# A change to a kernel

A Trainium2 kernel in Tile for eight cores. Each change is traced through the code before it is run; then its result is given, and at the end why.

## The inputs

From the reference program:

~~~python
D_MODEL = 1024
BATCH = 1
SEQ = 1024
DEPTH = 1
N_META = 16
GRID_W = 64
EPS = 1e-6
MLA_HEADS = 8
MLA_NOPE = 128
MLA_ROPE = 64
MLA_V = 128
MLA_Q_RANK = 256
MLA_KV_RANK = 256
MLA_WIDTH = MLA_HEADS * MLA_V
ROPE_BASE = 10000.0
Q_BLOCK = 128
NA_HEADS = 16
NA_HEAD_DIM = 64
NA_WIDTH = NA_HEADS * NA_HEAD_DIM
NA_WIN_R = 8
NA_WIN_C = 16
D_INNER = MLA_WIDTH + NA_WIDTH
IN_SIZES = (MLA_Q_RANK, MLA_KV_RANK, MLA_ROPE, MLA_WIDTH, NA_WIDTH, NA_WIDTH, NA_WIDTH, NA_WIDTH)
D_IN_PROJ = sum(IN_SIZES)
kernel_name = "hybrid_mla_neighbourhood_attention_encoder_layer"
_drawn_inputs = setup_float32
def setup_float32(seed: int = 0) -> dict:
    key = jax.random.key(0)
    ks = jax.random.split(key, 20)
    f32 = jnp.float32
    def nrm(k, shape, scale):
        return jax.random.normal(k, shape, f32) * scale
    def gain(k, shape):
        return 1.0 + 0.05 * jax.random.normal(k, shape, f32)
    return {
        "x": jax.random.normal(ks[0], (BATCH, SEQ, D_MODEL), f32),
        "meta_tokens": nrm(ks[1], (N_META, D_MODEL), 1.0),
        "norm_w": gain(ks[2], (DEPTH, D_MODEL)),
        "w_in": nrm(ks[3], (DEPTH, D_MODEL, D_IN_PROJ), D_MODEL ** -0.5),
        "q_lat_norm_w": gain(ks[4], (DEPTH, MLA_Q_RANK)),
        "kv_lat_norm_w": gain(ks[5], (DEPTH, MLA_KV_RANK)),
        "w_uq": nrm(ks[6], (DEPTH, MLA_Q_RANK, MLA_HEADS * (MLA_NOPE + MLA_ROPE)), MLA_Q_RANK ** -0.5),
        "w_ukv": nrm(ks[7], (DEPTH, MLA_KV_RANK, MLA_HEADS * (MLA_NOPE + MLA_V)), MLA_KV_RANK ** -0.5),
        "mla_qn_w": gain(ks[8], (DEPTH, MLA_NOPE)),
        "mla_qpe_w": gain(ks[9], (DEPTH, MLA_ROPE)),
        "mla_kn_w": gain(ks[10], (DEPTH, MLA_NOPE)),
        "mla_kpe_w": gain(ks[11], (DEPTH, MLA_ROPE)),
        "na_q_norm_w": gain(ks[12], (DEPTH, NA_HEAD_DIM)),
        "na_k_norm_w": gain(ks[13], (DEPTH, NA_HEAD_DIM)),
        "na_rel_bias": nrm(ks[14], (DEPTH, NA_HEADS, 2 * NA_WIN_R - 1, 2 * NA_WIN_C - 1), 0.5),
        "na_meta_bias": nrm(ks[15], (DEPTH, NA_HEADS, N_META), 0.5),
        "w_out": nrm(ks[16], (DEPTH, D_INNER, D_MODEL), D_INNER ** -0.5),
    }
def setup_float32(seed=0):
    import zlib
    import numpy as np
    out = dict(_drawn_inputs(seed))
    spreads = {}
    factors = {'norm_w': 7.907,
     'q_lat_norm_w': 8.0,
     'kv_lat_norm_w': 8.0,
     'mla_qn_w': 8.0,
     'mla_qpe_w': 8.0,
     'mla_kn_w': 8.0,
     'mla_kpe_w': 8.0,
     'na_q_norm_w': 8.0,
     'na_k_norm_w': 8.0,
     'na_meta_bias': 5.907}
    for name, (base, spread) in spreads.items():
        noise = np.random.default_rng([zlib.crc32(name.encode()), seed]).standard_normal(out[name].shape)
        drawn = base * np.exp(spread * noise) if base else spread * noise
        out[name] = jnp.asarray(drawn.astype(out[name].dtype))
    for name, factor in factors.items():
        out[name] = (out[name] * factor).astype(out[name].dtype)
    return out
def setup_inputs():
    return {k: jnp.asarray(v).astype(jnp.bfloat16) for k, v in setup_float32(0).items()}
~~~

## The kernel

This version passes the check below. Parts that the changes do not touch are left out, as marked.

~~~python
import numpy as np
import ml_dtypes
import concourse.bass as bass
from concourse import mybir
from concourse import replica_groups as RG
from contextlib import ExitStack
ALU = mybir.AluOpType
AF = mybir.ActivationFunctionType
AX = mybir.AxisListType
BF = mybir.dt.bfloat16
FH = mybir.dt.float16
F32 = mybir.dt.float32
EPS = 1e-6
ALL = [list(range(8))]
# ... lines 15 to 23 left out
def _tables():
# ... lines 25 to 29 left out
    ident = np.eye(128)
# ... lines 31 to 42 left out
    rope_m = np.zeros((128, 128), np.float32)
    rope_m[0:16] = rope[0:16]
    const = np.concatenate([b(ident), ident.astype(np.float16).view(ml_dtypes.bfloat16), b(mask), b(anti_p),
                            rope_m.view(ml_dtypes.bfloat16)], 1)
    return rope, np.ascontiguousarray(const).view(np.float32)
def kernel(tc, ins, outs):
    nc = tc.nc
    w_in, w_out = ins["w_in"], ins["w_out"]
    out = outs[0]
    rope_np, const_np = _tables()
    rope_d = nc.inline_tensor(rope_np, name="rope_tab")
    const_d = nc.inline_tensor(const_np, name="const_tab")
    sdma, gdma, adma = nc.sync.dma_start, nc.gpsimd.dma_start, nc.scalar.dma_start
    pid_s = nc.sync.partition_id()
    def bcast(src, n):
        return bass.AP(tensor=src.tensor, offset=src.offset, ap=[[0, 128], [1, n]])
    def row(src):
        return src.rearrange("(a b) -> a b", a=1)
# ... lines 61 to 66 stand in the diff
        def T(shape, dt, name):
            return cp.tile(shape, dt, name=name)
        def S(shape=(128, 512)):
            return sp_.tile(list(shape), F32, name="s")
        def O(shape):
            return op_.tile(list(shape), F32, name="o")
        def TP(dt):
            return tpp.tile([128, 8, 128], dt, name="tp")
        def after(first, then):
            tc.add_manual_dep(then.ins, first.ins.name,
                              mybir.DependencyInfo(mybir.DependencyClass.Sync, mybir.DependencyReason.DATA))
        E = mybir.EngineType
        manual = tc.manual_schedule(engines={E.PE, E.DVE, E.Activation, E.Pool, E.SP})
        manual.__enter__()
        x_own = T([128, 1024], BF, "x_own")
        sdma(out=x_own[:], in_=ins["x"][0])
        const_f = T([128, 384], F32, "const")
        adma(out=const_f[:], in_=const_d[:])
        const = const_f[:].bitcast(BF)
        ident = const[:, 0:128]
        identh = const[:, 128:256].bitcast(FH)
        mask = const[:, 256:320]
        anti = const[0:64, 320:512]
        rope_m = const[0:16, 512:768].bitcast(F32).unsqueeze(1)
        nw8 = T([8, 128], BF, "nw8")
        sdma(out=nw8[:], in_=ins["norm_w"][0].rearrange("(k p) -> k p", p=128))
        wl = T([128, 8, 576], BF, "wl")
        w_v = w_in[0].rearrange("(k p) c -> p k c", p=128)
        sdma(out=wl[:, 0:4, :], in_=w_v[:, 0:4, 0:576])
        vst = T([8, 128], BF, "vst")
        rst = T([30, 64], BF, "rst")
        nc.vector.memset(rst[:], 0.0)
        rel_v = ins["na_rel_bias"][0].rearrange("h r c -> (h r) c")
# ... lines 100 to 102 left out
        sdma(out=vst[0:2, :], in_=ins["q_lat_norm_w"][0].rearrange("(k p) -> k p", p=128))
        sdma(out=vst[2:4, :], in_=ins["kv_lat_norm_w"][0].rearrange("(k p) -> k p", p=128))
        rope_own = T([128, 1, 128], F32, "rope_own")
        sdma(out=rope_own[:, 0, :], in_=rope_d[bass.ds(pid_s * 128 + 16, 128), :])
        xm = T([16, 1024], BF, "xm")
        adma(out=xm[:], in_=ins["meta_tokens"][:])
        mb = T([128, 2, 16], BF, "mb")
        sdma(out=mb[:].rearrange("p a b -> p (a b)"), in_=bcast(ins["na_meta_bias"][0].rearrange("a b -> (a b)"), 32))
        wn = T([128, 8, 640], BF, "wn")
        offs = [1600, 2624, 3648, 576, 4672]
        for g in range(3):
            sdma(out=wn[:, :, g * 128:(g + 1) * 128], in_=w_v[:, :, bass.ds(pid_s * 128 + offs[g], 128)])
        wuq = T([128, 2, 192], BF, "wuq")
        wukv = T([128, 2, 256], BF, "wukv")
        rope_q = T([128, 8, 128], F32, "rope_q")
        late0 = [sdma(out=wuq[:], in_=ins["w_uq"][0].rearrange("(k p) c -> p k c", p=128)),
                 sdma(out=wukv[:], in_=ins["w_ukv"][0].rearrange("(k p) c -> p k c", p=128))]
        late1 = []
        for g in range(3, 5):
            late1.append(sdma(out=wn[:, :, g * 128:(g + 1) * 128], in_=w_v[:, :, bass.ds(pid_s * 128 + offs[g], 128)]))
        late1.append(sdma(out=rope_q[:], in_=rope_d[16:1040, :].rearrange("(t p) c -> p t c", p=128)))
        wo = T([128, 16, 1024], BF, "wo")
        wo_v = w_out[0].rearrange("(k p) c -> p k c", p=128)
        late2 = []
        for k in (0, 4, 8, 12):
            late2.append(sdma(out=wo[:, k:k + 4, :], in_=wo_v[:, k:k + 4, :]))
        gdma(out=vst[4:5, :], in_=row(ins["mla_qn_w"][0]))
        gdma(out=vst[5:6, :], in_=row(ins["mla_kn_w"][0]))
        for i, nm_ in ((6, "na_q_norm_w"), (7, "na_k_norm_w")):
            w_ = ins[nm_][0]
            gdma(out=vst[i:i + 1, :].rearrange("a (b c) -> a b c", b=2),
                 in_=bass.AP(tensor=w_.tensor, offset=w_.offset, ap=[[64, 1], [0, 2], [1, 64]]))
        pew = T([128, 2, 64], BF, "pew")
        gdma(out=pew[:, 1, :], in_=bcast(ins["mla_kpe_w"][0], 64))
        gdma(out=pew[:, 0, :], in_=bcast(ins["mla_qpe_w"][0], 64))
        mhalf = T([128, 16], F32, "mhalf")
        nc.vector.memset(mhalf[:], -0.5)
        NP = 4
        PNI = [T([128, 640], BF, f"pni{i}") for i in range(NP)]
        PNE = [T([128, 640], BF, f"pne{i}") for i in range(NP)]
        PM = [T([128, 1152], BF, f"pm{i}") for i in range(2)]
        Vm = T([128, 9, 129], BF, "Vm")
        qpe = T([128, 8, 128], FH, "qpe")
        rrel = T([64, 2, 16], BF, "rrel")
        lw = T([128, 5], F32, "lw")
        kTz = T([128, 2, 1040], FH, "kTz")
        Vna = T([128, 8, 2, 65], BF, "Vna")
        Vx = T([128, 5, 2, 65], BF, "Vx")
        gs = T([128, 8, 256], F32, "gs")
        qkn = T([128, 9, 256], FH, "qkn")
        jkn = [T([128, 4, 65], F32, f"jkn{i}") for i in range(2)]
        jkm = [T([128, 3, 129], F32, f"jkm{i}") for i in range(2)]
# ... lines 155 to 176 left out
        def eps_pow(dst, src, n, p=128):
# ... lines 178 to 180 left out
        sndh = T([128, 8, 128], FH, "sndh")
        hT = T([128, 8, 8, 128], FH, "hT")
        hm = T([128, 8, 16], FH, "hm")
# ... lines 184 to 210 left out
        h_ = h_norm(x_own[:], 128, ssq)
# ... lines 212 to 214 left out
        every = T([128, 8, 5, 128], FH, "every")
        msn = T([128, 5, 16], FH, "msn")
        with tc.collective(replica_groups=ALL, shared_outs=[hT[:], every[:]], sems=2) as cc:
            inc = cc.remote_dma_broadcast_einops(hT[:], sndh[:], remote_sem=cc.sems[0], repeat="R p a f -> S p R a f")
            cc.wait_inc(cc.sems[0], inc, acquire=[hT[:]])
# ... lines 220 to 224 left out
            wq2 = T([128, 2], F32, "wq2")
            nc.vector.tensor_scalar(wq2[:, 0:1], vec[:, 4:5], vec[:, 5:6], 128 * 192 ** -0.5, ALU.mult, ALU.mult)
            nc.vector.tensor_scalar(wq2[:, 1:2], vec[:, 6:7], vec[:, 7:8], 8.0, ALU.mult, ALU.mult)
            pewf = T([128, 2, 64], F32, "pewf")
            nc.vector.tensor_scalar(pewf[:, 0, :], pew[:, 0, :], 8 * 192 ** -0.5, None, ALU.mult)
            nc.vector.tensor_copy(pewf[:, 1, :], pew[:, 1, :])
            def rope_w(dst, tab, w, n):
                p = tab.shape[0]
                nc.vector.tensor_tensor(dst[:, :, 0:64], tab[:, :, 0:64], w.unsqueeze(1).to_broadcast([p, n, 64]), op=ALU.mult)
                nc.vector.tensor_tensor(dst[:, :, 64:96], tab[:, :, 64:96],
                                        w[:, 32:64].unsqueeze(1).to_broadcast([p, n, 32]), op=ALU.mult)
                nc.vector.tensor_tensor(dst[:, :, 96:128], tab[:, :, 96:128],
                                        w[:, 0:32].unsqueeze(1).to_broadcast([p, n, 32]), op=ALU.mult)
            def rope_apply(dst, src, tab, p, n):
                t1 = cp.tile([128, n, 64], F32, name=f"rope1_{n}", tag=f"rope1_{n}")
                t2 = cp.tile([128, n, 64], F32, name=f"rope2_{n}", tag=f"rope2_{n}")
                nc.vector.tensor_tensor(t1[0:p], src, tab[:, :, 0:64], op=ALU.mult)
                nc.vector.tensor_tensor(t2[0:p, :, 0:32], src[:, :, 32:64], tab[:, :, 64:96], op=ALU.mult)
                nc.vector.tensor_tensor(t2[0:p, :, 32:64], src[:, :, 0:32], tab[:, :, 96:128], op=ALU.mult)
                nc.vector.tensor_tensor(dst, t1[0:p], t2[0:p], op=ALU.add)
            rope_w(rope_own[:], rope_own[:], pewf[:, 1, :], 1)
            rmw = T([16, 1, 128], F32, "rmw")
            rope_w(rmw[:], rope_m, pewf[0:16, 1, :], 1)
            def lat_mm(lhs, p, with_q):
                pb = S()
                pk = O([128, 64])
                c0 = 0 if with_q else 256
                for k in range(8):
                    nc.tensor.matmul(pb[0:p, c0:512], lhsT=lhs[:, k, :], rhs=wl[:, k, c0:512], start=k == 0, stop=k == 7)
                    nc.tensor.matmul(pk[0:p], lhsT=lhs[:, k, :], rhs=wl[:, k, 512:576], start=k == 0, stop=k == 7)
                return pb, pk
            def lat_stats(pb, pk, p, with_q):
                ms = T([128, 3], F32, f"lat_ms{p}")
                tot = T([128, 3], F32, f"lat_tot{p}")
                jk = wk.tile([128, 256], F32, name="jk256")
                i0 = 0 if with_q else 1
                for i, (src, n) in enumerate([(pb[0:p, 0:256], 256), (pb[0:p, 256:512], 256), (pk[0:p], 64)]):
                    if i >= i0:
                        sq = nc.scalar.activation(jk[0:p, 0:n], src, AF.Square, scale=n ** -0.5, accum_out=ms[0:p, i:i + 1])
                eps_pow(tot[0:p, i0:3], ms[0:p, i0:3], 3 - i0, p)
                return tot, sq
            def lat_norm(pb, pk, tot, p, ropetab, with_q):
                ln = T([128, 640], FH, f"lat_n{p}")
                nc.vector.memset(ln[0:p, 576:640], 0.0)
                nc.scalar.activation(ln[0:p, 256:512], pb[0:p, 256:512], AF.Copy, scale=tot[0:p, 1:2])
                kp = T([128, 1, 64], F32, f"kp{p}")
                nc.vector.tensor_scalar(kp[0:p, 0, :], pk[0:p], tot[0:p, 2:3], None, ALU.mult)
                if with_q:
                    nc.vector.tensor_scalar(ln[0:p, 0:256], pb[0:p, 0:256], tot[0:p, 0:1], None, ALU.mult)
                rope_apply(ln[0:p, 512:576].unsqueeze(1), kp[0:p], ropetab, p, 1)
                return ln
            def lat_tr(ln, p, dst, with_q):
                tp = TP(FH)
                b0 = 0 if with_q else 2
                for i in range(b0, 5):
                    nc.tensor.transpose(tp[:, i, 0:p], ln[0:p, i * 128:(i + 1) * 128], identh[0:p, 0:p])
                return nc.vector.tensor_tensor(dst[:, b0:5, :], tp[:, b0:5, 0:p],
                                               lw[:, b0:5].unsqueeze(2).to_broadcast([128, 5 - b0, p]), op=ALU.mult)
            X = T([128, 32, 64], BF, "X")
            def toep_mm(q):
                pb = S([128, 16, 32])
                for kc in range(16):
                    o = 63 - (q * 16 + kc)
                    nc.tensor.matmul(pb[:, kc, :], lhsT=anti[:, o:o + 128], rhs=rrel[:].rearrange("p a b -> p (a b)"), start=True, stop=True)
                return pb
            def toep_ev(q, pb):
                nc.vector.tensor_tensor(X[:, :, q * 16:(q + 1) * 16].rearrange("p a k -> p k a"), pb[:],
                                        mask[:, q * 16:(q + 1) * 16].unsqueeze(2).to_broadcast([128, 16, 32]), op=ALU.add)
            pb, pk = lat_mm(sndh, 128, True)
            late_memsets()
            hm_ = h_norm(xm[:], 16, ssqm)
            tpb = [toep_mm(0), toep_mm(1)]
            tot, sq = lat_stats(pb, pk, 128, True)
            for d in late0:
                after(sq, d)
            toep_ev(0, tpb[0])
            ln = lat_norm(pb, pk, tot, 128, rope_own[:], True)
            toep_ev(1, tpb[1])
            h_transpose(hm_, 16, hm)
            ev = lat_tr(ln, 128, snd, True)
            for d in late1:
                after(ev, d)
            inc = cc.remote_dma_broadcast_einops(every[:], snd[:], remote_sem=cc.sems[1], repeat="R p a f -> S p R a f")
            cc.wait_inc(cc.sems[1], inc, acquire=[every[:]])
        tpb = [toep_mm(2), toep_mm(3)]
        toep_ev(2, tpb[0])
        toep_ev(3, tpb[1])
        pb, pk = lat_mm(hm, 16, False)
# ... lines 313 to 319 stand in the diff
            nc.gpsimd.tensor_copy(XI[:, hh, 0:576], Xf[:, hh, 3 * 64:12 * 64])
            nc.gpsimd.tensor_copy(XI[:, hh, 576:592], mb[:, hh, :])
# ... lines 322 to 564 stand in the diff
                dst = RG.logical_to_physical_core_id(base, 0)
# ... lines 566 to 574 stand in the diff
~~~

## The check

Each version is built for the chip and then run in the instruction-level simulator with its race detector on. The run must end, and the outputs must be finite and agree with the reference within bounds. A version can fail by a data race, a semaphore race, a deadlock, NaN or inf, wrong values, a read of memory that it has not written, or a refusal by the build. The simulator fills memory that was never written with NaN and refuses most reads of bytes that still belong to an earlier tile. Tile gives a tile its slot at its first write; tiles of one tag take their slots in the order in which the code first writes them, while other ready work may be reordered; a deadlock over slots is found when the kernel is built.

## Change 1, to the kernel above

~~~diff
--- before.py
+++ after.py
@@ -61,6 +61,7 @@
     with ExitStack() as st:
         cp = st.enter_context(tc.sbuf_pool(name="const", bufs=1))
         wk = st.enter_context(tc.sbuf_pool(name="work", bufs=3))
+        sm = st.enter_context(tc.sbuf_pool(name="small", bufs=8))
         sp_ = st.enter_context(tc.psum_pool(name="s", bufs=4))
         tpp = st.enter_context(tc.psum_pool(name="tp", bufs=2))
         op_ = st.enter_context(tc.psum_pool(name="op", bufs=2))
@@ -313,7 +314,6 @@
         tot, sq = lat_stats(pb, pk, 16, False)
         ln = lat_norm(pb, pk, tot, 16, rmw[:], False)
         lat_tr(ln, 16, msn, False)
-        manual.__exit__(None, None, None)
         Xf = X[:].rearrange("p (h i) k -> p h (i k)", h=2)
         XI = T([128, 2, 592], BF, "XI")
         for hh in range(2):
@@ -322,243 +322,336 @@
             nc.gpsimd.memset(XI[0:64, hh, 512:576], -30000.0)
             nc.gpsimd.memset(XI[64:128, hh, 0:64], -30000.0)
         qT = T([128, 1024], FH, "qT")
-        def qk_norm(pb, p, jk, dst):
-            nc.scalar.activation(jk[0:p, :, 0:64], pb.rearrange("p (a b) -> p a b", b=64), AF.Square)
-            ms = wk.tile([128, 4], F32, name="ms4")
-            nc.vector.tensor_reduce(ms[0:p], jk[0:p], AX.X, ALU.add)
-            r = wk.tile([128, 4], F32, name="r4")
-            nc.gpsimd.tensor_tensor(r[0:p], ms[0:p], mhalf[0:p, 0:4], op=ALU.pow)
-            nc.vector.tensor_tensor(dst.rearrange("p (a b) -> p a b", b=64), pb.rearrange("p (a b) -> p a b", b=64),
-                                    r[0:p].unsqueeze(2).to_broadcast([p, 4, 64]), op=ALU.mult)
-        pb = S()
-        for k in range(8):
-            nc.tensor.matmul(pb[0:16, 0:384], lhsT=hm[:, k, :], rhs=wn[:, k, 0:384], start=k == 0, stop=k == 7)
-        qk_norm(pb[0:16, 0:256], 16, jkn[1], qkn[0:16, 8, :])
-        vm_src = pb[0:16, 256:384].rearrange("p (h d) -> p h d", h=2)
-        nc.scalar.copy(Vx[0:16, 4, :, 0:64], vm_src)
-        for i in range(4):
-            nc.scalar.copy(Vx[64:80, i, :, 0:64], vm_src)
-        tp = TP(FH)
-        nc.tensor.transpose(tp[:, 0, 0:16], qkn[0:16, 8, 128:256], identh[0:16, 0:16])
-        nc.vector.tensor_copy(kTz[0:64, 0, 1024:1040], tp[0:64, 0, 0:16])
-        nc.vector.tensor_copy(kTz[64:128, 1, 1024:1040], tp[64:128, 0, 0:16])
-        def in_qkv(t):
-            pb = S()
-            for k in range(8):
-                nc.tensor.matmul(pb[:, 0:384], lhsT=hT[:, t, k, :], rhs=wn[:, k, 0:384], start=k == 0, stop=k == 7)
-            qk_norm(pb[:, 0:256], 128, jkn[t % 2], qkn[:, t, :])
-            nc.scalar.copy(Vna[:, t, :, 0:64], pb[:, 256:384].rearrange("p (h d) -> p h d", h=2))
-            if t >= 4:
-                nc.gpsimd.tensor_copy(Vx[0:64, t - 4, :, :], Vna[0:64, t, :, :])
-            if t % 4 == 3:
-                tp = TP(FH)
-                for i in range(4):
-                    nc.tensor.transpose(tp[:, i, :], qkn[:, t - 3 + i, 0:128], identh)
-                    nc.tensor.transpose(tp[:, 4 + i, :], qkn[:, t - 3 + i, 128:256], identh)
-                sl = slice((t - 3) * 128, (t + 1) * 128)
-                nc.vector.tensor_scalar(qT[:, sl], tp[:, 0:4, :].rearrange("p a b -> p (a b)"), wq2[:, 1:2], None, ALU.mult)
-                nc.vector.tensor_copy(kTz[0:64, 0, sl], tp[0:64, 4:8, :].rearrange("p a b -> p (a b)"))
-                nc.scalar.copy(kTz[64:128, 1, sl], tp[64:128, 4:8, :].rearrange("p a b -> p (a b)"))
-        def in_g(t):
-            pg = O([128, 256])
-            for k in range(8):
-                nc.tensor.matmul(pg[:], lhsT=hT[:, t, k, :], rhs=wn[:, k, 384:640], start=k == 0, stop=k == 7)
-            th = wk.tile([128, 256], F32, name="th")
-            nc.scalar.activation(th[:], pg[:], AF.Tanh, scale=0.5)
-            return nc.vector.scalar_tensor_tensor(gs[:, t, :], th[:], 1.0, pg[:], ALU.add, ALU.mult)
         qnT = T([128, 1024], FH, "qnT")
         qpT = T([128, 1024], FH, "qpT")
         knT = T([128, 1040], FH, "knT")
         mq = T([128, 9, 2, 128], FH, "mq")
         qpr = T([128, 8, 64], F32, "qpr")
-        def up_proj(t):
-            p = 128 if t < 8 else 16
-            src = every[:, t] if t < 8 else msn
-            jk = jkm[t % 2]
-            pb = S([128, 448])
-            if t < 8:
+        yT = [sndh[:].bitcast(BF), h_[:].bitcast(BF).rearrange("p (a b) -> p a b", b=128)]
+        yr = [T([128, 8, 128], BF, f"yr{i}") for i in range(2)]
+        smx = T([128, 8, 16], F32, "smx")
+        nmx = T([128, 8], F32, "nmx")
+        vmeta = T([16, 2, 64], BF, "vmeta")
+        EDGE = {0: 7, 1: 5, 6: 3, 7: 1}
+        cnt = {"i": 0, "e": 0, "m": 0}
+        flat = lambda ap: ap.rearrange("p a b -> p (a b)")
+        class Unit:
+            def a(self): pass
+            def b0(self): pass
+            def b1(self): pass
+            def c(self): pass
+            def dp(self): pass
+            def dn(self): pass
+            def ta(self): pass
+            def tc_(self): pass
+            def dv(self): pass
+            def e(self): pass
+            def f(self): pass
+        class InQKV(Unit):
+            def __init__(self, t):
+                self.t, self.p = t, (128 if t < 8 else 16)
+            def a(self):
+                self.pb = S()
+                for k in range(8):
+                    l = hT[:, self.t, k, :] if self.t < 8 else hm[:, k, :]
+                    nc.tensor.matmul(self.pb[0:self.p, 0:384], lhsT=l, rhs=wn[:, k, 0:384], start=k == 0, stop=k == 7)
+            def c(self):
+                t, p, pb = self.t, self.p, self.pb
+                jk = jkn[t % 2]
+                nc.scalar.activation(jk[0:p, :, 0:64], pb[0:p, 0:256].rearrange("p (a b) -> p a b", b=64), AF.Square)
+                v = pb[0:p, 256:384].rearrange("p (h d) -> p h d", h=2)
+                nc.scalar.copy(Vna[:, t, :, 0:64] if t < 8 else vmeta[:], v)
+                ms = sm.tile([128, 4], F32, name="ms4")
+                nc.vector.tensor_reduce(ms[0:p], jk[0:p], AX.X, ALU.add)
+                self.r = sm.tile([128, 4], F32, name="r4")
+                nc.gpsimd.tensor_tensor(self.r[0:p], ms[0:p], mhalf[0:p, 0:4], op=ALU.pow)
+                if t == 8:
+                    for i in range(4):
+                        nc.gpsimd.tensor_copy(Vx[64:80, i, :, 0:64], vmeta[:])
+                    nc.gpsimd.tensor_copy(Vx[0:16, 4, :, 0:64], vmeta[:])
+                elif t >= 4:
+                    nc.gpsimd.tensor_copy(Vx[0:64, t - 4, :, :], Vna[0:64, t, :, :])
+            def dn(self):
+                t, p = self.t, self.p
+                nc.vector.tensor_tensor(qkn[0:p, t, :].rearrange("p (a b) -> p a b", b=64),
+                                        self.pb[0:p, 0:256].rearrange("p (a b) -> p a b", b=64),
+                                        self.r[0:p].unsqueeze(2).to_broadcast([p, 4, 64]), op=ALU.mult)
+        class InG(Unit):
+            def __init__(self, t):
+                self.t = t
+            def a(self):
+                self.pg = O([128, 256])
+                for k in range(8):
+                    nc.tensor.matmul(self.pg[:], lhsT=hT[:, self.t, k, :], rhs=wn[:, k, 384:640], start=k == 0, stop=k == 7)
+            def c(self):
+                th = wk.tile([128, 256], F32, name="th")
+                nc.scalar.activation(th[:], self.pg[:], AF.Tanh, scale=0.5)
+                nc.vector.scalar_tensor_tensor(gs[:, self.t, :], th[:], 1.0, self.pg[:], ALU.add, ALU.mult)
+        class QKT(Unit):
+            def __init__(self, g):
+                self.g = g
+            def ta(self):
+                self.tp = TP(FH)
+                if self.g == 2:
+                    nc.tensor.transpose(self.tp[:, 0, 0:16], qkn[0:16, 8, 128:256], identh[0:16, 0:16])
+                    return
+                for i in range(4):
+                    nc.tensor.transpose(self.tp[:, i, :], qkn[:, self.g * 4 + i, 0:128], identh)
+                for i in range(4):
+                    nc.tensor.transpose(self.tp[:, 4 + i, :], qkn[:, self.g * 4 + i, 128:256], identh)
+            def tc_(self):
+                tp = self.tp
+                if self.g == 2:
+                    nc.vector.tensor_copy(kTz[0:64, 0, 1024:1040], tp[0:64, 0, 0:16])
+                    nc.vector.tensor_copy(kTz[64:128, 1, 1024:1040], tp[64:128, 0, 0:16])
+                    return
+                sl = slice(self.g * 512, self.g * 512 + 512)
+                nc.scalar.activation(qT[:, sl], flat(tp[:, 0:4, :]), AF.Copy, scale=wq2[:, 1:2])
+                nc.vector.tensor_copy(kTz[0:64, 0, sl], flat(tp[0:64, 4:8, :]))
+                nc.vector.tensor_copy(kTz[64:128, 1, sl], flat(tp[64:128, 4:8, :]))
+        class Up(Unit):
+            def __init__(self, t):
+                self.t, self.p = t, (128 if t < 8 else 16)
+            def a(self):
+                t, p = self.t, self.p
+                src = every[:, t] if t < 8 else msn
+                self.pb = pb = S([128, 448])
+                if t < 8:
+                    for b in range(2):
+                        nc.tensor.matmul(pb[:, 0:192], lhsT=src[:, b, :], rhs=wuq[:, b, :], start=b == 0, stop=b == 1)
                 for b in range(2):
-                    nc.tensor.matmul(pb[:, 0:192], lhsT=src[:, b, :], rhs=wuq[:, b, :], start=b == 0, stop=b == 1)
-            for b in range(2):
-                mm = nc.tensor.matmul(pb[0:p, 192:448], lhsT=src[:, 2 + b, 0:p], rhs=wukv[:, b, :], start=b == 0, stop=b == 1)
-            if t == 0:
-                for d in late2:
-                    after(mm, d)
-            ms = wk.tile([128, 4], F32, name="ms4")
-            r = wk.tile([128, 4], F32, name="r4")
-            qk = pb[:, 0:384].rearrange("p (a b) -> p a b", b=192)[:, :, 0:128]
-            if t < 8:
-                nc.scalar.activation(jk[:, 0:2, 0:128], qk, AF.Square)
-                nc.scalar.activation(jk[:, 2, 0:64], pb[:, 128:192], AF.Square)
-                nc.vector.tensor_reduce(ms[:, 0:3], jk[:], AX.X, ALU.add)
-                nc.gpsimd.tensor_tensor(r[:, 0:3], ms[:, 0:3], mhalf[:, 0:3], op=ALU.pow)
-                nc.vector.tensor_tensor(mq[:, t], qk, r[:, 0:2].unsqueeze(2).to_broadcast([128, 2, 128]), op=ALU.mult)
-                nc.scalar.activation(qpr[:, t, :], pb[:, 128:192], AF.Copy, scale=r[:, 2:3])
-            else:
-                nc.scalar.activation(jk[0:p, 1, 0:128], pb[0:p, 192:320], AF.Square)
-                nc.vector.tensor_reduce(ms[0:p, 1:2], jk[0:p, 1, :], AX.X, ALU.add)
-                nc.gpsimd.tensor_tensor(r[0:p, 1:2], ms[0:p, 1:2], mhalf[0:p, 0:1], op=ALU.pow)
-                nc.vector.tensor_scalar(mq[0:p, t, 1, :], pb[0:p, 192:320], r[0:p, 1:2], None, ALU.mult)
-            nc.scalar.copy(Vm[0:p, t, 0:128], pb[0:p, 320:448])
-            if t == 8:
-                tp = TP(FH)
-                nc.tensor.transpose(tp[:, 0, 0:16], mq[0:16, 8, 1, :], identh[0:16, 0:16])
-                nc.vector.tensor_copy(knT[:, 1024:1040], tp[:, 0, 0:16])
-            elif t % 4 == 3:
-                rope_apply(qpe[:, t - 3:t + 1, 0:64], qpr[:, t - 3:t + 1, :], rope_q[:, t - 3:t + 1, :], 128, 4)
-                sl = slice((t - 3) * 128, (t + 1) * 128)
+                    mm = nc.tensor.matmul(pb[0:p, 192:448], lhsT=src[:, 2 + b, 0:p], rhs=wukv[:, b, :], start=b == 0, stop=b == 1)
+                if t == 0:
+                    for d in late2:
+                        after(mm, d)
+                self.qk = pb[:, 0:384].rearrange("p (a b) -> p a b", b=192)[:, :, 0:128]
+            def c(self):
+                t, p, pb = self.t, self.p, self.pb
+                jk = jkm[t % 2]
+                ms = sm.tile([128, 4], F32, name="ms4")
+                self.r = r = sm.tile([128, 4], F32, name="r4")
+                if t < 8:
+                    nc.scalar.activation(jk[:, 0:2, 0:128], self.qk, AF.Square)
+                    nc.scalar.activation(jk[:, 2, 0:64], pb[:, 128:192], AF.Square)
+                    nc.scalar.copy(Vm[0:p, t, 0:128], pb[0:p, 320:448])
+                    nc.vector.tensor_reduce(ms[:, 0:3], jk[:], AX.X, ALU.add)
+                    nc.gpsimd.tensor_tensor(r[:, 0:3], ms[:, 0:3], mhalf[:, 0:3], op=ALU.pow)
+                else:
+                    nc.scalar.activation(jk[0:p, 1, 0:128], pb[0:p, 192:320], AF.Square)
+                    nc.scalar.copy(Vm[0:p, t, 0:128], pb[0:p, 320:448])
+                    nc.vector.tensor_reduce(ms[0:p, 1:2], jk[0:p, 1, :], AX.X, ALU.add)
+                    nc.gpsimd.tensor_tensor(r[0:p, 1:2], ms[0:p, 1:2], mhalf[0:p, 0:1], op=ALU.pow)
+            def dn(self):
+                t, p, r = self.t, self.p, self.r
+                if t < 8:
+                    nc.vector.tensor_tensor(mq[:, t], self.qk, r[:, 0:2].unsqueeze(2).to_broadcast([128, 2, 128]), op=ALU.mult)
+                    nc.scalar.activation(qpr[:, t, :], self.pb[:, 128:192], AF.Copy, scale=r[:, 2:3])
+                else:
+                    nc.vector.tensor_scalar(mq[0:p, t, 1, :], self.pb[0:p, 192:320], r[0:p, 1:2], None, ALU.mult)
+        class UpT(Unit):
+            def __init__(self, g):
+                self.g = g
+            def ta(self):
+                g = self.g
+                self.tp = tp = TP(FH)
+                if g == 2:
+                    nc.tensor.transpose(tp[:, 0, 0:16], mq[0:16, 8, 1, :], identh[0:16, 0:16])
+                    return
+                for i in range(4):
+                    nc.tensor.transpose(tp[:, i, :], mq[:, g * 4 + i, 0, :], identh)
+                for i in range(4):
+                    nc.tensor.transpose(tp[:, 4 + i, :], mq[:, g * 4 + i, 1, :], identh)
+            def tc_(self):
+                g, tp = self.g, self.tp
+                if g == 2:
+                    nc.vector.tensor_copy(knT[:, 1024:1040], tp[:, 0, 0:16])
+                    return
+                sl = slice(g * 512, g * 512 + 512)
+                nc.scalar.activation(qnT[:, sl], flat(tp[:, 0:4, :]), AF.Copy, scale=wq2[:, 0:1])
+                nc.vector.tensor_copy(knT[:, sl], flat(tp[:, 4:8, :]))
+                rope_apply(qpe[:, g * 4:g * 4 + 4, 0:64], qpr[:, g * 4:g * 4 + 4, :], rope_q[:, g * 4:g * 4 + 4, :], 128, 4)
+            def dp(self):
+                g = self.g
+                if g == 2:
+                    return
                 tp = TP(FH)
                 for i in range(4):
-                    nc.tensor.transpose(tp[:, i, :], mq[:, t - 3 + i, 0, :], identh)
-                    nc.tensor.transpose(tp[:, 4 + i, :], mq[:, t - 3 + i, 1, :], identh)
-                nc.vector.tensor_scalar(qnT[:, sl], tp[:, 0:4, :].rearrange("p a b -> p (a b)"), wq2[:, 0:1], None, ALU.mult)
-                nc.scalar.copy(knT[:, sl], tp[:, 4:8, :].rearrange("p a b -> p (a b)"))
-                tp = TP(FH)
-                for i in range(4):
-                    nc.tensor.transpose(tp[:, i, :], qpe[:, t - 3 + i, :], identh)
-                nc.scalar.copy(qpT[:, sl], tp[:, 0:4, :].rearrange("p a b -> p (a b)"))
-        yT = [T([128, 8, 128], BF, f"yT{i}") for i in range(2)]
-        yr = [T([128, 8, 128], BF, f"yr{i}") for i in range(2)]
-        cnt = {"i": 0, "e": 0}
-        EDGE = {0: 7, 1: 5, 6: 3, 7: 1}
-        def na_tile(t):
-            edge = t in EDGE
-            t0 = min(max(t - 2, 0), 4)
-            lhs = qT[:, t * 128:(t + 1) * 128]
-            o2 = O([128, 2, 65])
-            sb2 = S([128, 2, 80])
-            for hh in range(2):
-                sa = S()
-                nc.tensor.matmul(sa[:], lhsT=lhs, rhs=kTz[:, hh, t0 * 128:t0 * 128 + 512], start=True, stop=True)
-                if not edge:
-                    nc.tensor.matmul(sb2[:, hh, 0:64], lhsT=lhs, rhs=kTz[:, hh, t0 * 128 + 512:t0 * 128 + 576], start=True, stop=True)
-                nc.tensor.matmul(sb2[:, hh, 64:80], lhsT=lhs, rhs=kTz[:, hh, 1024:1040], start=True, stop=True)
-                sbias = wk.tile([128, 592], F32, name="sbias")
-                nm = wk.tile([128, 3], F32, name="nm")
-                if edge:
-                    n = 528
-                    b1, b2 = Xf[:, hh, EDGE[t] * 64:EDGE[t] * 64 + 512], mb[:, hh, :]
-                    s2 = sb2[:, hh, 64:80]
-                else:
-                    n = 592
-                    b1, b2 = XI[:, hh, 0:512], XI[:, hh, 512:592]
-                    s2 = sb2[:, hh, :]
-                nc.vector.tensor_tensor_reduce(sbias[:, 0:512], sa[:], b1, -1.0, 3.0e38, ALU.add, ALU.min, nm[:, 0:1])
-                nc.vector.tensor_tensor_reduce(sbias[:, 512:n], s2, b2, -1.0, 3.0e38, ALU.add, ALU.min, nm[:, 1:2])
-                nc.vector.tensor_tensor(nm[:, 2:3], nm[:, 0:1], nm[:, 1:2], op=ALU.min)
-                if edge:
-                    P = PNE[cnt["e"] % NP]
-                    cnt["e"] += 1
-                else:
-                    P = PNI[cnt["i"] % NP]
-                    cnt["i"] += 1
-                nc.scalar.activation(P[:, 0:n], sbias[:, 0:n], AF.Exp, bias=nm[:, 2:3], scale=-1.0)
+                    nc.tensor.transpose(tp[:, i, :], qpe[:, g * 4 + i, :], identh)
+                nc.vector.tensor_copy(qpT[:, g * 512:g * 512 + 512], flat(tp[:, 0:4, :]))
+        class RopeW(Unit):
+            def c(self):
+                rope_w(rope_q[:], rope_q[:], pewf[:, 0, :], 8)
+        class NA(Unit):
+            def __init__(self, t):
+                self.t = t
+                self.edge = t in EDGE
+                self.t0 = min(max(t - 2, 0), 4)
+            def a(self):
+                t, t0 = self.t, self.t0
+                lhs = qT[:, t * 128:(t + 1) * 128]
+                self.rem = O([128, 2, 80])
+                for hh in range(2):
+                    if not self.edge:
+                        nc.tensor.matmul(self.rem[:, hh, 0:64], lhsT=lhs, rhs=kTz[:, hh, t0 * 128 + 512:t0 * 128 + 576], start=True, stop=True)
+                    nc.tensor.matmul(self.rem[:, hh, 64:80], lhsT=lhs, rhs=kTz[:, hh, 1024:1040], start=True, stop=True)
+                self.sa = []
+                for hh in range(2):
+                    sa = S()
+                    nc.tensor.matmul(sa[:], lhsT=lhs, rhs=kTz[:, hh, t0 * 128:t0 * 128 + 512], start=True, stop=True)
+                    self.sa.append(sa)
+            def bias(self, hh):
+                e = self.edge
+                b1 = Xf[:, hh, EDGE[self.t] * 64:EDGE[self.t] * 64 + 512] if e else XI[:, hh, 0:512]
+                nc.vector.tensor_tensor_reduce(self.sb[hh][:, 0:512], self.sa[hh][:], b1, -1.0, 3.0e38, ALU.add, ALU.min, self.nm[:, hh, 0:1])
+            def b0(self):
+                e = self.edge
+                self.n = n = 528 if e else 592
+                self.sb = [wk.tile([128, 592], F32, name="sbias") for _ in range(2)]
+                self.nm = nm = sm.tile([128, 2, 3], F32, name="nmn")
+                for hh in range(2):
+                    b2 = mb[:, hh, :] if e else XI[:, hh, 512:592]
+                    s2 = self.rem[:, hh, 64:80] if e else self.rem[:, hh, :]
+                    nc.vector.tensor_tensor_reduce(self.sb[hh][:, 512:n], s2, b2, -1.0, 3.0e38, ALU.add, ALU.min, nm[:, hh, 1:2])
+                self.bias(0)
+            def b1(self):
+                self.bias(1)
+                nc.vector.tensor_tensor(self.nm[:, :, 2:3], self.nm[:, :, 0:1], self.nm[:, :, 1:2], op=ALU.min)
+            def c(self):
+                self.P = []
+                for hh in range(2):
+                    k = "e" if self.edge else "i"
+                    P = (PNE if self.edge else PNI)[cnt[k] % NP]
+                    cnt[k] += 1
+                    nc.scalar.activation(P[:, 0:self.n], self.sb[hh][:, 0:self.n], AF.Exp, bias=self.nm[:, hh, 2:3], scale=-1.0)
+                    self.P.append(P)
+            def dp(self):
+                self.tp = []
+                self.PT = [wk.tile([128, 5, 128], BF, name="ptn") for _ in range(2)]
+                for hh in range(2):
+                    tp = TP(BF)
+                    for j in range(5):
+                        nc.tensor.transpose(tp[:, j, :], self.P[hh][:, j * 128:(j + 1) * 128], ident)
+                    self.tp.append(tp)
+                nc.scalar.copy(self.PT[0][:], self.tp[0][:, 0:5, :])
+            def dv(self):
+                nc.vector.tensor_copy(self.PT[1][:], self.tp[1][:, 0:5, :])
+            def e(self):
+                t = self.t
+                o2 = O([128, 2, 65])
+                for hh in range(2):
+                    for j in range(5):
+                        rhs = Vna[:, self.t0 + j, hh, :] if j < 4 else Vx[:, 4 if self.edge else t - 2, hh, :]
+                        nc.tensor.matmul(o2[:, hh, :], lhsT=self.PT[hh][:, j, :], rhs=rhs, start=j == 0, stop=j == 4)
+                ri = sm.tile([128, 2], F32, name="ri")
+                nc.vector.reciprocal(ri[:], flat(o2[:, :, 64:65]))
+                self.y = wk.tile([128, 128], BF, name="yn")
+                yo = wk.tile([128, 128], F32, name="yo")
+                for hh in range(2):
+                    nc.scalar.activation(yo[:, hh * 64:hh * 64 + 64], o2[:, hh, 0:64], AF.Copy, scale=ri[:, hh:hh + 1])
+                nc.gpsimd.tensor_tensor(self.y[:], yo[:], gs[:, t, 128:256], op=ALU.mult)
+            half = 0
+            def f(self):
                 tp = TP(BF)
-                for j in range(5):
-                    nc.tensor.transpose(tp[:, j, :], P[:, j * 128:(j + 1) * 128], ident)
-                PT = wk.tile([128, 5, 128], BF, name="ptn")
-                if hh == 0:
-                    nc.vector.tensor_copy(PT[:], tp[:, 0:5, :])
-                else:
-                    nc.scalar.copy(PT[:], tp[:, 0:5, :])
-                for j in range(5):
-                    rhs = Vna[:, t0 + j, hh, :] if j < 4 else Vx[:, 4 if edge else t - 2, hh, :]
-                    nc.tensor.matmul(o2[:, hh, :], lhsT=PT[:, j, :], rhs=rhs, start=j == 0, stop=j == 4)
-            ri = wk.tile([128, 2], F32, name="ri")
-            nc.vector.reciprocal(ri[:], o2[:, :, 64:65].rearrange("p a b -> p (a b)"))
-            y = wk.tile([128, 128], BF, name="yn")
-            yo = wk.tile([128, 128], F32, name="yo")
-            for hh in range(2):
-                nc.scalar.activation(yo[:, hh * 64:hh * 64 + 64], o2[:, hh, 0:64], AF.Copy, scale=ri[:, hh:hh + 1])
-            nc.gpsimd.tensor_tensor(y[:], yo[:], gs[:, t, 128:256], op=ALU.mult)
-            tp = TP(BF)
-            last = nc.tensor.transpose(tp[:, 0, :], y[:], ident)
-            nc.vector.tensor_copy(yT[0][:, t, :], tp[:, 0, :])
-            return last
-        smx = T([128, 8, 16], F32, "smx")
-        nmx = T([128, 8], F32, "nmx")
-        def mla_meta():
-            ob = O([128, 8, 16])
-            for t in range(8):
-                ql = slice(t * 128, (t + 1) * 128)
-                nc.tensor.matmul(ob[:, t, :], lhsT=qnT[:, ql], rhs=knT[:, 1024:1040], start=True, stop=False)
-                nc.tensor.matmul(ob[:, t, :], lhsT=qpT[:, ql], rhs=msn[:, 4, :], start=False, stop=True)
-            nc.scalar.copy(smx[:], ob[:])
-            nc.vector.tensor_reduce(nmx[:], smx[:], AX.X, ALU.max, negate=True)
-        def mla_tile(t):
-            ql = slice(t * 128, (t + 1) * 128)
-            sc = [S(), S()]
-            for c in range(2):
-                nc.tensor.matmul(sc[c][:], lhsT=qnT[:, ql], rhs=knT[:, c * 512:(c + 1) * 512], start=True, stop=False)
-            for c in range(2):
-                nc.tensor.matmul(sc[c][:], lhsT=qpT[:, ql], rhs=every[:, c * 4:(c + 1) * 4, 4, :], start=False, stop=True)
-            nm = wk.tile([128, 3], F32, name="nm")
-            for c in range(2):
-                nc.vector.tensor_reduce(nm[:, c:c + 1], sc[c][:], AX.X, ALU.max, negate=True)
-            nc.vector.scalar_tensor_tensor(nm[:, 2:3], nm[:, 0:1], nm[:, 1:2], nmx[:, t:t + 1], ALU.min, ALU.min)
-            P = PM[t % 2]
-            for c in range(2):
-                nc.scalar.activation(P[:, c * 512:(c + 1) * 512], sc[c][:], AF.Exp, bias=nm[:, 2:3])
-            nc.scalar.activation(P[:, 1024:1040], smx[:, t, :], AF.Exp, bias=nm[:, 2:3])
-            PT = wk.tile([128, 9, 128], BF, name="ptm")
-            for h in range(2):
-                n = 4 + h
-                tp = TP(BF)
-                for j in range(n):
-                    nc.tensor.transpose(tp[:, j, :], P[:, (h * 4 + j) * 128:(h * 4 + j + 1) * 128], ident)
-                if h == 0:
-                    nc.scalar.copy(PT[:, 0:4, :], tp[:, 0:4, :])
-                else:
-                    nc.vector.tensor_copy(PT[:, 4:9, :], tp[:, 0:5, :])
-            o2 = O([128, 129])
-            for j in range(9):
-                nc.tensor.matmul(o2[:], lhsT=PT[:, j, :], rhs=Vm[:, j, :], start=j == 0, stop=j == 8)
-            ri = wk.tile([128, 2], F32, name="ri")
-            nc.vector.reciprocal(ri[:, 0:1], o2[:, 128:129])
-            y = wk.tile([128, 128], BF, name="yn")
-            yo = wk.tile([128, 128], F32, name="yo")
-            nc.scalar.activation(yo[:], o2[:, 0:128], AF.Copy, scale=ri[:, 0:1])
-            nc.gpsimd.tensor_tensor(y[:], yo[:], gs[:, t, 0:128], op=ALU.mult)
-            tp = TP(BF)
-            last = nc.tensor.transpose(tp[:, 0, :], y[:], ident)
-            nc.vector.tensor_copy(yT[1][:, t, :], tp[:, 0, :])
-            return last
-        def a2a(i):
-            with tc.collective(replica_groups=ALL, shared_outs=[yr[i][:]], sems=1) as cc:
-                inc = cc.remote_dma_broadcast_einops(yr[i][:], yT[i][:], remote_sem=cc.sems[0], rearrange="R p S f -> S p R f")
-                cc.wait_inc(cc.sems[0], inc, acquire=[yr[i][:]])
-        for t in range(4):
-            in_qkv(t)
-        for t in range(4):
-            in_g(t)
-        rope_w(rope_q[:], rope_q[:], pewf[:, 0, :], 8)
-        for t in [8] + list(range(8)):
-            up_proj(t)
-        mla_meta()
-        order = "M0 I4 N0 G4 M1 I5 N1 G5 M2 I6 G6 M3 I7 G7 N2 M4 N3 M5 N4 M6 N5 M7 A1 N6 N7 A0".split()
-        for o in order:
-            last = {"M": mla_tile, "I": in_qkv, "G": in_g, "N": na_tile, "A": a2a}[o[0]](int(o[1]))
-            if o == "N7":
-                lastn = last
-            if o == "G5":
-                with tc.issue_after(last.ins):
-                    for i in range(2):
-                        nc.vector.memset(yr[i][:, 0, 0:2], 0.0)
+                nc.tensor.transpose(tp[:, 0, :], self.y[:], ident)
+                nc.vector.tensor_copy(yT[self.half][:, self.t, :], tp[:, 0, :])
+        class MetaS(Unit):
+            def ta(self):
+                self.ob = ob = O([128, 8, 16])
+                for t in range(8):
+                    ql = slice(t * 128, (t + 1) * 128)
+                    nc.tensor.matmul(ob[:, t, :], lhsT=qnT[:, ql], rhs=knT[:, 1024:1040], start=True, stop=False)
+                    nc.tensor.matmul(ob[:, t, :], lhsT=qpT[:, ql], rhs=msn[:, 4, :], start=False, stop=True)
+            def tc_(self):
+                nc.scalar.copy(smx[:], self.ob[:])
+                nc.vector.tensor_reduce(nmx[:], smx[:], AX.X, ALU.max, negate=True)
+        class MLA(Unit):
+            half = 1
+            def __init__(self, t):
+                self.t = t
+            def a(self):
+                ql = slice(self.t * 128, (self.t + 1) * 128)
+                self.sc = sc = [S(), S()]
+                for c in range(2):
+                    nc.tensor.matmul(sc[c][:], lhsT=qnT[:, ql], rhs=knT[:, c * 512:(c + 1) * 512], start=True, stop=False)
+                    nc.tensor.matmul(sc[c][:], lhsT=qpT[:, ql], rhs=every[:, c * 4:(c + 1) * 4, 4, :], start=False, stop=True)
+            def b0(self):
+                self.nm = sm.tile([128, 3], F32, name="nmm")
+                nc.vector.tensor_reduce(self.nm[:, 0:1], self.sc[0][:], AX.X, ALU.max, negate=True)
+            def b1(self):
+                nm = self.nm
+                nc.vector.tensor_reduce(nm[:, 1:2], self.sc[1][:], AX.X, ALU.max, negate=True)
+                nc.vector.scalar_tensor_tensor(nm[:, 2:3], nm[:, 0:1], nm[:, 1:2], nmx[:, self.t:self.t + 1], ALU.min, ALU.min)
+            def c(self):
+                self.P = P = PM[cnt["m"] % 2]
+                cnt["m"] += 1
+                for c in range(2):
+                    nc.scalar.activation(P[:, c * 512:(c + 1) * 512], self.sc[c][:], AF.Exp, bias=self.nm[:, 2:3])
+                nc.scalar.activation(P[:, 1024:1040], smx[:, self.t, :], AF.Exp, bias=self.nm[:, 2:3])
+            def dp(self):
+                self.PT = wk.tile([128, 9, 128], BF, name="ptm")
+                self.tp = []
+                for h in range(2):
+                    tp = TP(BF)
+                    for j in range(4 + h):
+                        nc.tensor.transpose(tp[:, j, :], self.P[:, (h * 4 + j) * 128:(h * 4 + j + 1) * 128], ident)
+                    self.tp.append(tp)
+                nc.scalar.copy(self.PT[:, 0:4, :], self.tp[0][:, 0:4, :])
+            def dv(self):
+                nc.vector.tensor_copy(self.PT[:, 4:9, :], self.tp[1][:, 0:5, :])
+            def e(self):
+                o2 = O([128, 129])
+                for j in range(9):
+                    nc.tensor.matmul(o2[:], lhsT=self.PT[:, j, :], rhs=Vm[:, j, :], start=j == 0, stop=j == 8)
+                ri = sm.tile([128, 2], F32, name="ri")
+                nc.vector.reciprocal(ri[:, 0:1], o2[:, 128:129])
+                self.y = wk.tile([128, 128], BF, name="yn")
+                yo = wk.tile([128, 128], F32, name="yo")
+                nc.scalar.activation(yo[:], o2[:, 0:128], AF.Copy, scale=ri[:, 0:1])
+                nc.gpsimd.tensor_tensor(self.y[:], yo[:], gs[:, self.t, 0:128], op=ALU.mult)
+            f = NA.f
+        I, G, U, N, M = InQKV, InG, Up, NA, MLA
+        steps = [[I(0)], [I(1)], [I(2)], [I(3)], [I(8), U(8)], [G(0), U(0)], [G(1), U(1), QKT(0), RopeW()],
+                 [G(2), U(2), QKT(2)], [G(3), U(3)], [I(4), U(4), UpT(2)], [I(5), U(5)], [I(6), U(6), UpT(0)],
+                 [I(7), U(7)], [G(4), N(0)], [G(5), N(1)], [G(6), UpT(1), QKT(1)], [G(7), N(2)]]
+        n1 = len(steps)
+        steps += [[N(3)], [MetaS(), M(0)]] + [[u] for u in (N(4), M(1), N(5), M(2), N(6), M(3), N(7), M(4), M(5), M(6), M(7))]
+        order = [("dn", 1), ("t", 0), ("a", 0), ("b0", 0), ("dp", 2), ("b1", 0), ("dv", 2), ("c", 0), ("e", 3), ("f", 4)]
+        def run_step(i):
+            for st_, lag in order:
+                if 0 <= i - lag < len(steps):
+                    for u in steps[i - lag]:
+                        if st_ == "t":
+                            u.ta()
+                            u.tc_()
+                            continue
+                        getattr(u, st_)()
+                        if st_ == "f" and isinstance(u, NA) and u.t == 7:
+                            exchange(0)
+                        if st_ == "f" and isinstance(u, MLA) and u.t == 7:
+                            exchange(1)
+        def exchange(i):
+            inc = cc.remote_dma_broadcast_einops(yr[i][:], yT[i], remote_sem=cc.sems[i], rearrange="R p S f -> S p R f")
+            cc.wait_inc(cc.sems[i], inc, acquire=[yr[i][:]])
+        for i in range(n1):
+            run_step(i)
         res = [T([128, 256], BF, f"res{c}") for c in range(4)]
         fin = hT[:].rearrange("p r k f -> p r (k f)").bitcast(BF)
         finq = [fin[:, :, q * 256:(q + 1) * 256] for q in range(4)]
-        with tc.issue_after(lastn.ins):
-            pbs = [S([128, 256]) for q in range(4)]
+        o_v = out[0].rearrange("(a p) b -> p a b", p=128)
+        with tc.collective(replica_groups=ALL, shared_outs=[fin, yr[0][:], yr[1][:]], sems=6) as cc:
+            pbs = []
+            for i in range(n1, len(steps) + 4):
+                run_step(i)
+                q = i - len(steps)
+                if q >= 0:
+                    pbs.append(S([128, 256]))
+                    for R in range(8):
+                        nc.tensor.matmul(pbs[q][:], lhsT=yr[0][:, R, :], rhs=wo[:, 8 + R, q * 256:(q + 1) * 256], start=R == 0, stop=False)
             for q in range(4):
                 for R in range(8):
-                    nc.tensor.matmul(pbs[q][:], lhsT=yr[1][:, R, :], rhs=wo[:, R, q * 256:(q + 1) * 256], start=R == 0, stop=False)
-        o_v = out[0].rearrange("(a p) b -> p a b", p=128)
-        for q in range(4):
-            pq = pbs[q][:]
-            for R in range(8):
-                nc.tensor.matmul(pq, lhsT=yr[0][:, R, :], rhs=wo[:, 8 + R, q * 256:(q + 1) * 256], start=False, stop=R == 7)
-            nc.vector.tensor_tensor(res[q][:], pq, x_own[:, q * 256:(q + 1) * 256], op=ALU.add)
-        with tc.collective(replica_groups=ALL, shared_outs=[fin], sems=4) as cc:
+                    nc.tensor.matmul(pbs[q][:], lhsT=yr[1][:, R, :], rhs=wo[:, R, q * 256:(q + 1) * 256], start=False, stop=R == 7)
+                nc.vector.tensor_tensor(res[q][:], pbs[q][:], x_own[:, q * 256:(q + 1) * 256], op=ALU.add)
+            manual.__exit__(None, None, None)
             for arm in tc.SwitchCoreId(engines=[mybir.EngineType.Pool], n=128):
                 me = arm.logical % 8
                 base = arm.logical - me
@@ -566,9 +659,9 @@
                 ad = RG.CoreAddress.from_physical(dst)
                 masks = [RG.get_dma_mask_from_physical(RG.logical_to_physical_core_id(base + q, 0), dst) for q in range(8)]
                 for q in range(4):
-                    cc.remote_dma(finq[q][:, me, :], res[q][:], remote_sem=cc.sems[q], pid=ad.pnc, routing_id=ad.rid, dma_engine_mask=masks[me])
+                    cc.remote_dma(finq[q][:, me, :], res[q][:], remote_sem=cc.sems[2 + q], pid=ad.pnc, routing_id=ad.rid, dma_engine_mask=masks[me])
                 if me == 0:
                     for q in range(4):
-                        cc.wait_inc(cc.sems[q], sum(bin(m).count("1") for m in masks), acquire=[finq[q]])
+                        cc.wait_inc(cc.sems[2 + q], sum(bin(m).count("1") for m in masks), acquire=[finq[q]])
         for q in range(4):
             sdma(out=o_v[:, :, q * 256:(q + 1) * 256], in_=finq[q])
~~~

### Trace

1. The hunks in order.
   - A pool `sm` (8 bufs) is added.
   - `manual.__exit__` moves from before `Xf` to inside the last collective, so all work between the two places keeps code order on each engine.
   - The per-tile functions become `Unit` classes run by `run_step` with lags: `dn` 1, `dp`/`dv` 2, `e` 3, `f` 4.
   - `yT` becomes views of `sndh` and `h_`; the `yr` memsets go.
   - Meta values pass through `vmeta`.
   - The two `a2a` collectives merge into the final one, with `sems=6`: indices 0 and 1 for `exchange`, 2 to 5 for the result.

2. Step indices by hand. `I0..I3` are 0 to 3, `[I8,U8]` 4, `G0..G3` with `U0..U3` 5 to 8, `I4..I7` with `U4..U7` 9 to 12, `[G4,N0]` 13, `[G5,N1]` 14, `[G6,UpT1,QKT1]` 15, `[G7,N2]` 16. So `n1` is 17. Then N3 17, MetaS and M0 18, N4 19, M1 20, N5 21, M2 22, N6 23, M3 24, N7 25, and M4 to M7 at 26 to 29. The length is 30 and the last run is 33.

3. Is each operand produced before its use?
   - `QKT(0)` at 6 reads `qkn` 0 to 3, whose last `dn` is in run 4.
   - `QKT(2)` at 7 reads `qkn` 8, written in run 5. `QKT(1)` at 15 reads 4 to 7, written by run 13.
   - N0 and N1 are edge tiles with `t0 = 0` and read `kTz` 0:512 plus meta, ready by run 7. N2 reads 512:576, written in run 15.
   - `UpT(0)` at 11 follows the `dn` of U3 in run 9, and `rope_q` was scaled at 6. `UpT(1).dp` is in run 17, so `qpT` is whole before MetaS in 18.
   - `gs` is whole after run 16; the first `e` is also run 16 (N0), which reads `gs[:, 0]` from run 5.
   Every producer comes first.

4. PSUM slots, tag `s`, four banks. `I` and `U` take one each in `a` and release it in the next run's `dn`, which stands first in `order`. A step with both holds two. `NA` and `MLA` take two and finish by `b1` or `c` of the same run. The four `pbs` come in runs 30 to 33, with no other user left. It fits.

5. Tag `tp`, two banks. `ta` and `tc_` are called back to back. `dp` of NA takes two; the first is read in `dp`, the second in `dv`, with only `b1` between. `f` comes later in the run. In no run does another tile ask for a bank between `dp` and `dv`.

6. Work tag `ptn`, three slots, is the tight place. `self.PT = [wk.tile([128, 5, 128], BF, name="ptn") for _ in range(2)]` stands in `dp` (lag 2), and the last reads are in `e` (lag 3), later in `order`. N0 and N1 are adjacent. In run 15 N0 writes two slots. In run 16 N1 wants two more before N0's `e`: four against three. Is that a cycle?
   - The slot is taken at the first write. `PT[0]` of N1 is written by ACT in `dp` and takes the third slot. `PT[1]` is written by DVE in `dv` and must wait for N0's release.
   - That release comes from N0's `o2` matmuls on PE. Ahead of them on PE stand N1's ten transposes, which need `P` from run 14 and both `tp` banks, freed by run 15.
   - The matmuls also need a bank of tag `o`; that is the next step.

7. Tag `o`, two banks, in run 16: G7's `pg`, then N2's `rem`, then N0's `o2`. `pg` is released by DVE's `scalar_tensor_tensor` in `c`, behind the blocked `dv`. `rem` is released by `b0`, which DVE runs before `dv`. With slots drawn from the free ones, `o2` takes the bank of `rem`, PE proceeds, the first `ptn` slot frees and DVE continues. Only a strictly rotating choice would hand `o2` the bank of `pg` and close a cycle; the description is of a free pool, so it stays a residual risk.

8. The second adjacent pair, N2 and N3, meets in run 19. The `o` users there are N4's `rem`, freed in `b0`, and N2's `o2`. MetaS's `ob` ended in run 18. No DVE work behind `dv` is needed. From then on NA steps alternate with MLA, whose `ptm` needs at most two of three slots.

9. Other reused buffers. `sbias`: two live of three, ended by `c`. `yn`: one written in `e`, one read in `f`, two of three. `PNI`: N4 rewrites slots 0 and 1 in run 19 after N2's `dp` in 18. `PM`: M6 rewrites slot 0 in run 28, where M4's `dp` precedes `c`; M7 in 29 likewise after M5's `dp`. `r4` lives one run out of eight slots.

10. Accumulation groups. `rem` holds single closed matmuls at separate columns. A start clears bits, not data, over the bank, as the Trainium skill's PSUM page states, so finished columns survive. `pbs[q]` opens with `yr[0]` and closes with `yr[1]`, each in its own bank, with no other group there. ACT and DVE reading one `tp` bank are different engines on one tile, which are serialised.

11. Operand legality. The Pool copies take `vmeta`, in SBUF, so no PSUM operand reaches GpSimd. Moving partitions 0:16 to 64:80 crosses cores, but producer and reader are on different engines (`vmeta` is written by ACT), which is a tracked dependency. The Trainium skill does not forbid the shift. ACT scales `wq2[:, 1:2]` are `[128,1]` operands. Shapes agree: `XI[:, hh, 512:592]` against 80 columns of `rem`.

12. The removed `yr` memsets: is a locally unwritten shared output a fault? `every` is created two printed lines before its collective and is listed in `shared_outs` unwritten, in a kernel that passes, so a locally unwritten shared output is no fault. `wait_inc(..., acquire=[yr[i][:]])` precedes each matmul that reads it: exchange 0 in run 29, first read in run 30; exchange 1 in run 33, reads in the last loop.

13. `fin` aliases `hT`. The collective opens after run 16, and the last `hT` read is G7's `a` in run 16, so the entry follows every local read. Each core sends before its wait in `exchange`, so the cores do not wait in a circle. `cc` in the closure resolves to the later collective, and six semaphores are used once each.

14. `yT[0]` over `sndh`: the first write is N0's `f` in run 17. Earlier readers are `lat_mm` and the first broadcast, both traced accesses of the tile. `yT[1]` needs `h_` to be a 1024-wide 2-byte tile with its own slot; `h_norm` is left out, so this is not decided here. The DMA read of `sndh` is a tracked read before the write.

15. Weighing. No certain fault appears. The riskiest access is N1's `PT[1]` write in `dv` of run 16, closed by `nc.tensor.matmul(o2[:, hh, :], lhsT=self.PT[hh][:, j, :], ...)` running on the bank freed by `b0`. A slot deadlock there is the main alternative; a pass is the forecast.

Verdict before the run: it passes the check (chance of passing: 69 in 100).

### Result

The version passed the check.

## Why change 1 passed

A near version deadlocked:

~~~text
concourse.bass_interp.DeadlockException: Deadlock detected!
Tile s_844 (needed by I-845, InstMatmult from kernel.py::497) is waiting for a slot of tag 's' (without tag= or offset=, a tile's tag is its name) of pool 's' (bufs=4); all of that tag's slots are held by s_753, s_762, s_801, s_810.
If the tiles on a line above must be live at the same time, raise bufs= for their tag or give some of them another tag.
Core 0, ins I-847, InstMatmult from kernel.py::497 deadlocked waiting for instruction I-845, InstMatmult from kernel.py::497 to start in instruction I-847
[cut]
~~~

From that version to this one (the hunks that bear on the fault; 7 others are left out):

~~~diff
--- before.py
+++ after.py
@@ -369,5 +372,5 @@
                 elif t >= 4:
                     nc.gpsimd.tensor_copy(Vx[0:64, t - 4, :, :], Vna[0:64, t, :, :])
-            def dv(self):
+            def dn(self):
                 t, p = self.t, self.p
                 nc.vector.tensor_tensor(qkn[0:p, t, :].rearrange("p (a b) -> p a b", b=64),
@@ -439,5 +442,5 @@
                     nc.vector.tensor_reduce(ms[0:p, 1:2], jk[0:p, 1, :], AX.X, ALU.add)
                     nc.gpsimd.tensor_tensor(r[0:p, 1:2], ms[0:p, 1:2], mhalf[0:p, 0:1], op=ALU.pow)
-            def dv(self):
+            def dn(self):
                 t, p, r = self.t, self.p, self.r
                 if t < 8:
@@ -613,9 +616,13 @@
         n1 = len(steps)
         steps += [[N(3)], [MetaS(), M(0)]] + [[u] for u in (N(4), M(1), N(5), M(2), N(6), M(3), N(7), M(4), M(5), M(6), M(7))]
-        order = [("a", 0), ("b0", 0), ("dp", 2), ("b1", 0), ("dv", 2), ("c", 0), ("e", 3), ("f", 4)]
+        order = [("dn", 1), ("t", 0), ("a", 0), ("b0", 0), ("dp", 2), ("b1", 0), ("dv", 2), ("c", 0), ("e", 3), ("f", 4)]
         def run_step(i):
             for st_, lag in order:
                 if 0 <= i - lag < len(steps):
                     for u in steps[i - lag]:
+                        if st_ == "t":
+                            u.ta()
+                            u.tc_()
+                            continue
                         getattr(u, st_)()
                         if st_ == "f" and isinstance(u, NA) and u.t == 7:
~~~

The tightest place is tag `s`, with four slots, where N0 follows the last projections. `InQKV.a` and `Up.a` each take one slot. The read that ends its life is `dn`, run one step later and first in `order` through `("dn", 1)`. I6 and U6 (step 11) are therefore released in run 12, and I7 and U7 (step 12) at the head of run 13. N0's two `sa` tiles then ask for slots with nothing ahead still to be released.

In the near version those reads stood in `dv`, at lag 2. In run 13 the four slots held I6, U6, I7 and U7. The message lists four holders, s_753, s_762, s_801 and s_810; it does not name the units, but tiles and instructions share one numbering, and each gap of nine (753 to 762, 801 to 810) is one tile and the eight matmuls of `InQKV.a` before the tile of `Up.a`: two I/U pairs, and the last two before N0 are these. `I-845`, the matmul into the first `sa`, wanted a fifth. The reads that free I6 and U6 came in `dv`, after `b0`, and DVE, in code order, stopped in `b0` at `bias(0)`, which reads that `sa`. PE waited for DVE and DVE for PE. Earlier I/U steps survived because no DVE work ahead of `dv` there read the new tiles.

The deciding rule, a slot freed only after its last reader under fixed engine order, comes from the code and the message.

The trace in hindsight. The forecast was right. Step 4 decided it: release in the "next run's `dn`, which stands first in `order`" leaves N0 no held `s` slot. It did not single out N0's `b0`, but its count covers it.

Step 11 is false in "Moving partitions 0:16 to 64:80 crosses cores": Pool cores are counted from each operand's start partition, so these 16 partitions are one core's share on both sides.

Step 7 guessed that slots come from a free pool; the pass settles that the build finds no cycle there. Step 14 left `h_` to the unprinted `h_norm`; the pass shows only that the checker objects to nothing there. Behaviour on a chip: not run.

To carry over. When a kernel under fixed engine order is staged by lag, count for each PSUM tag the tiles alive at each `a`, and check that the read freeing the oldest does not stand, on its engine, behind a read of the tile now asking for a slot.
